# A change to a kernel

A Trainium2 kernel in raw Bass for eight cores. Each change is traced through the code before it is run; then its result is given, and at the end why.

## The inputs

From the reference program:

~~~python
D_MODEL = 1024
BATCH = 8
SEQ = 4096
DEPTH = 1
HEAD_DIM = 64
DIL_GROUPS = ((128, 1), (512, 4), (2048, 16))
DIL_HEADS = 4
DIL_WIDTH = len(DIL_GROUPS) * DIL_HEADS * HEAD_DIM
DIL_OUT = DIL_HEADS * HEAD_DIM
SWA_Q_HEADS = 16
SWA_KV_HEADS = 2
SWA_REP = SWA_Q_HEADS // SWA_KV_HEADS
SWA_WINDOW = 128
SWA_Q_WIDTH = SWA_Q_HEADS * HEAD_DIM
SWA_KV_WIDTH = SWA_KV_HEADS * HEAD_DIM
N_ALIBI_HEADS = SWA_Q_HEADS + len(DIL_GROUPS) * DIL_HEADS
ATTN_BLOCK = 128
SPLIT_SIZES = (DIL_WIDTH, DIL_WIDTH, DIL_WIDTH, SWA_Q_WIDTH, SWA_KV_WIDTH, SWA_KV_WIDTH, D_MODEL, D_MODEL)
SPLIT_POINTS = tuple(sum(SPLIT_SIZES[:i + 1]) for i in range(len(SPLIT_SIZES) - 1))
IN_COLS = sum(SPLIT_SIZES)
N_EXPERTS = 32
TOP_K = 4
D_FF = 1024
SWIGLU_LIMIT = 7.0
SWIGLU_ALPHA = 1.702
MOE_BLOCK = 128
LN_EPS = 1e-5
DEEPNORM_ALPHA = (2 * DEPTH) ** 0.25
DEEPNORM_BETA = (8 * DEPTH) ** -0.25
NEG_INF = -1e30
def setup_inputs(seed: int = 0) -> dict:
    key = jax.random.key(seed)
    ks = jax.random.split(key, 20)
    f32 = jnp.float32
    beta = DEEPNORM_BETA
    col_scale = jnp.concatenate([
        jnp.ones((2 * DIL_WIDTH,), f32), jnp.full((DIL_WIDTH,), beta, f32),
        jnp.ones((SWA_Q_WIDTH + SWA_KV_WIDTH,), f32), jnp.full((SWA_KV_WIDTH,), beta, f32),
        jnp.ones((2 * D_MODEL,), f32)])
    nrm = lambda k, shape: jax.random.normal(k, shape, f32)
    return {
        "x": nrm(ks[0], (BATCH, SEQ, D_MODEL)),
        "w_in": nrm(ks[1], (DEPTH, D_MODEL, IN_COLS)) * (D_MODEL ** -0.5) * col_scale,
        "sinks": 0.5 * nrm(ks[2], (DEPTH, SWA_Q_HEADS)),
        "w_proj_a": nrm(ks[3], (DEPTH, DIL_OUT, D_MODEL)) * (DIL_OUT ** -0.5),
        "w_proj_b": nrm(ks[4], (DEPTH, SWA_Q_WIDTH, D_MODEL)) * (SWA_Q_WIDTH ** -0.5),
        "w_out": nrm(ks[5], (DEPTH, D_MODEL, D_MODEL)) * (D_MODEL ** -0.5) * beta,
        "ln1_g": 1.0 + 0.05 * nrm(ks[6], (DEPTH, D_MODEL)),
        "ln1_b": 0.02 * nrm(ks[7], (DEPTH, D_MODEL)),
        "router_w": nrm(ks[8], (DEPTH, D_MODEL, N_EXPERTS)) * (D_MODEL ** -0.5),
        "router_b": 0.01 * nrm(ks[9], (DEPTH, N_EXPERTS)),
        "w_gate": nrm(ks[10], (DEPTH, N_EXPERTS, D_MODEL, D_FF)) * (D_MODEL ** -0.5),
        "b_gate": 0.02 * nrm(ks[11], (DEPTH, N_EXPERTS, D_FF)),
        "w_up": nrm(ks[12], (DEPTH, N_EXPERTS, D_MODEL, D_FF)) * (D_MODEL ** -0.5),
        "b_up": 0.02 * nrm(ks[13], (DEPTH, N_EXPERTS, D_FF)),
        "w_down": nrm(ks[14], (DEPTH, N_EXPERTS, D_FF, D_MODEL)) * (D_FF ** -0.5) * beta,
        "b_down": 0.02 * nrm(ks[15], (DEPTH, N_EXPERTS, D_MODEL)),
        "ln2_g": 1.0 + 0.05 * nrm(ks[16], (DEPTH, D_MODEL)),
        "ln2_b": 0.02 * nrm(ks[17], (DEPTH, D_MODEL)),
    }
~~~

## The kernel

This version passes the check below. Parts that the changes do not touch are left out, as marked.

~~~python
import numpy as np
from contextlib import ExitStack
import concourse.bass as bass
import concourse.mybir as mybir
from concourse.bass_utils import run_bass_kernel_spmd
F32 = mybir.dt.float32
BF16 = mybir.dt.bfloat16
I32 = mybir.dt.int32
U32 = mybir.dt.uint32
AF = mybir.ActivationFunctionType
ALU = mybir.AluOpType
AX = mybir.AxisListType
S = 4096
D = 1024
NT = S // 128
NCORES = 8
ALPHA = 2.0 ** 0.25
LN_EPS = 1e-5
NEG = -1.0e30
NE = 32
CAP = 640
NB = CAP // 128
SG = CAP // 2
NSLOT = NE * CAP
# ... lines 25 to 28 left out
DIL = [1, 1, 4, 16]
def host_consts():
    ident = np.eye(128, dtype=np.float32)
# ... lines 32 to 34 left out
    for m, (maxd, scale) in enumerate(MASKS):
# ... lines 36 to 45 left out
def acc_count(bu):
    na = 0
# ... lines 48 to 50 left out
class Own:
    def __init__(self, sem):
        self.sem, self.n = sem, 0
    def mark(self, inst):
        inst.then_inc(self.sem, 1)
        self.n += 1
def build():
# ... lines 58 to 60 left out
    ident_d = nc.dram_tensor("ident", [128, 128], F32, kind="ExternalInput").ap()
# ... lines 62 to 66 left out
    wpa_d = nc.dram_tensor("w_proj_a", [256, D], F32, kind="ExternalInput").ap()
    wpb_d = nc.dram_tensor("w_proj_b", [D, D], F32, kind="ExternalInput").ap()
    wo_d = nc.dram_tensor("w_out", [D, D], F32, kind="ExternalInput").ap()
    lnp_d = nc.dram_tensor("lnp", [128, 4 * D], F32, kind="ExternalInput").ap()
    rw_d = nc.dram_tensor("router_w", [D, 32], F32, kind="ExternalInput").ap()
    rb_d = nc.dram_tensor("rb", [128, 32], F32, kind="ExternalInput").ap()
    cst_d = nc.dram_tensor("cst", [128, 320], F32, kind="ExternalInput").ap()
    wgate_d = nc.dram_tensor("w_gate", [32, D, D], F32, kind="ExternalInput").ap()
    wup_d = nc.dram_tensor("w_up", [32, D, D], F32, kind="ExternalInput").ap()
    wdown_d = nc.dram_tensor("w_down", [32, D, D], F32, kind="ExternalInput").ap()
    bgu_d = nc.dram_tensor("bgu", [128, 512], F32, kind="ExternalInput").ap()
# ... lines 78 to 84 stand in the diff
            return st.enter_context(nc.sbuf_tensor("sb_" + name, shape, dt))
        def ps(name, shape, dt, st=es):
            return st.enter_context(nc.psum_tensor("ps_" + name, shape, dt))
        def sem(name):
            return es.enter_context(nc.semaphore(name))
# ... lines 90 to 93 left out
        ident = sb("ident", [128, 128], F32)
        identb = sb("identb", [128, 128], BF16)
# ... lines 96 to 98 left out
        idx_all = sb("idx_all", [128, NT * 4], I32)
        gate_all = sb("gate_all", [128, NT * 4], F32)
        cst = sb("cst", [128, 320], F32)
        utri, ones_f, iota_e, ebase = cst[:, 0:128], cst[:, 128:256], cst[:, 256:288], cst[:, 288:320]
        pX = ExitStack()
        xT = sb("xT", [128, 8, S], BF16, pX)
        v_own = Own(sem("v_own"))
# ... lines 106 to 113 left out
        def sp_0(e):
            e.dma_start(out=ident[:], in_=ident_d).then_inc(d_ident, 16)
# ... lines 116 to 150 left out
        with ExitStack() as p1:
            QT = [sb("QT%d" % i, [128, S], BF16, p1) for i in range(2)]
# ... lines 153 to 177 left out
        def pool_1(e):
# ... lines 179 to 183 left out
            for ji, (g, p) in enumerate(JOBS):
                par = ji % 2
# ... lines 186 to 199 left out
        def pe_1(e):
# ... lines 201 to 227 left out
            for ji, (g, p) in enumerate(JOBS):
                par, r, n0 = ji % 2, DIL[g], first_group(ji)
# ... lines 230 to 279 left out
        def evac_to(n):
# ... lines 281 to 289 left out
            dst = QT[ji % 2] if k < 8 else KTd
# ... lines 291 to 295 left out
        def act_1(e):
            for ji, (g, p) in enumerate(JOBS):
                r = DIL[g]
                nbs = NT // r
                for n in range(0 if ji == 0 else first_group(ji), first_group(ji) + (8 if g == 0 else 24), 2):
                    e.wait_ge(s1_pj, n + 1)
                    dst, src = evac_to(n)
# ... lines 303 to 322 left out
        def dve_1(e):
            for ji, (g, p) in enumerate(JOBS):
# ... lines 325 to 327 left out
                for n in range(1 if ji == 0 else first_group(ji) + 1, first_group(ji) + (8 if g == 0 else 24), 2):
                    e.wait_ge(s1_pj, n + 1)
                    dst, src = evac_to(n)
# ... lines 331 to 333 left out
                for qb in range(NT + 1):
# ... lines 335 to 345 left out
                    if qb >= 1 and (qb - 1) % 2 == 1 and g != 1:
                        bu = (32 * ji + qb - 1) // 2
                        e.wait_ge(s1_pv, 2 * bu + 2)
                        if g == 0:
                            b4, half = (bu % 16) // 2, bu % 2
                            si, hs = b4 % 2, slice(half * 256, half * 256 + 256)
# ... lines 352 to 395 left out
        with ExitStack() as p2:
            wg = sb("wg", [128, 8, 2048], BF16, p2)
# ... lines 398 to 405 left out
            sg = sb("sg", [128, 2048], F32, p2)
# ... lines 407 to 413 left out
            stats = sb("stats", [128, 12], F32, p2)
            mv = sb("mv", [128, 8], F32, p2)
            lg = sb("lg", [128, 32], F32, p2)
            top8 = sb("top8", [128, 8], F32, p2)
            idx8 = sb("idx8", [128, 8], U32, p2)
            idxf = sb("idxf", [128, 8], F32, p2)
            negmax = sb("negmax", [128, 1], F32, p2)
            e4 = sb("e4", [128, 4], F32, p2)
            s4 = sb("s4", [128, 2], F32, p2)
            mask = sb("mask", [128, 32], F32, p2)
# ... lines 424 to 431 stand in the diff
        F, CT, CL = B[0:5], B[5:7], B[7]
        d_c2, d_w2, d_x2 = sem("d_c2"), sem("d_w2"), sem("d_x2")
        d_oT = [sem("d_oT%d" % i) for i in range(2)]
# ... lines 435 to 437 left out
        s2_rt, s2_lg, s2_ps = sem("s2_rt"), sem("s2_lg"), sem("s2_pos")
        s2_sg, s2_mTa, s2_yTa, s2_sq, s2_na, s2_yb, s2_e4 = (sem("s2_" + n) for n in
                                                           ("sg", "mTa", "yTa", "sqrt", "na", "ybf", "e4"))
# ... lines 441 to 447 stand in the diff
                            in_=w_in_v[:, :, C_GA + n4 * 512:C_GA + (n4 + 1) * 512]).then_inc(d_w2, 16)
            e.dma_start(out=wpa[:], in_=wpa_d.rearrange("(c p) d -> p c d", p=128)).then_inc(d_w2, 16)
            for hf in range(2):
                hs = slice(hf * 512, (hf + 1) * 512)
                e.dma_start(out=wpb[:, :, hs], in_=wpb_d.rearrange("(c p) d -> p c d", p=128)[:, :, hs]).then_inc(d_w2, 16)
                e.dma_start(out=wo[:, :, hs], in_=wo_d.rearrange("(c p) d -> p c d", p=128)[:, :, hs]).then_inc(d_w2, 16)
        def sp_2w(e):
            e.dma_start(out=cst[:], in_=cst_d).then_inc(d_c2, 16)
            e.dma_start(out=rw[:], in_=rw_d.rearrange("(dc p) e -> p dc e", p=128)).then_inc(d_c2, 16)
            e.dma_start(out=rb[:], in_=rb_d).then_inc(d_c2, 16)
            e.dma_start(out=ln1[:].rearrange("p a d -> p (a d)"), in_=lnp_d[:, 0:2048]).then_inc(d_c2, 16)
        def weights_2(e):
# ... lines 460 to 466 stand in the diff
                        e.wait_ge(s2_p, 4 * (a - 1))
                    e.dma_start(out=oTt[a % 2][:], in_=oT_d[:, :, ts].rearrange("c p t -> p c t")).then_inc(d_oT[a % 2], 16)
# ... lines 469 to 480 stand in the diff
                    n4 = half * 2 + n2
                    if half == 0 and n2 == 0:
                        if a >= 1:
                            e.wait_ge(s2_mTv, a)
                    elif half == 0:
# ... lines 486 to 489 left out
                    for dc in range(8):
# ... lines 491 to 493 left out
            def proj(a, which):
                nck, w_, c0 = (2, wpa, 8) if which == 0 else (8, wpb, 0)
                for hf in range(2):
# ... lines 497 to 500 left out
                    else:
                        e.wait_ge(s2_m, 4 * a + 1 + hf)
# ... lines 503 to 506 left out
            def tail(a):
                for hf in range(2):
                    e.wait_ge(s2_m1, 2 * a + 1 + hf)
# ... lines 510 to 514 left out
                    for c4 in range(4):
                        c = hf * 4 + c4
                        m = e.transpose(out=F[(4, 0)[hf]][:, c4 * 128:(c4 + 1) * 128], in_=m1[:, c * 128:(c + 1) * 128],
                                        identity=ident[:])
# ... lines 519 to 521 left out
                for hf in range(2):
                    e.wait_ge(s2_m, 4 * a + 3 + hf)
# ... lines 524 to 527 left out
            def router_tr(c):
                e.wait_ge(s2_y, c + 1)
# ... lines 530 to 532 left out
                for hf in range(2):
                    for c4 in range(4):
                        k = hf * 4 + c4
                        m = e.transpose(out=CT[hf][:, c4 * 128:(c4 + 1) * 128], in_=y32s[c % 2][:, k * 128:(k + 1) * 128],
                                        identity=ident[:])
                    m.then_inc(s2_rt, 1)
            def logits(c):
                e.wait_ge(s2_yTa, c + 1)
                e.wait_ge(s2_yTv, c + 1)
                if c >= 1:
                    e.wait_ge(s2_clr, c)
                for dc in range(8):
                    m = e.matmul(out=CL[:, 0:32], lhsT=yT[:, dc, :], rhs=rw[:, dc, :], start=(dc == 0), stop=(dc == 7))
                m.then_inc(s2_lg, 1)
# ... lines 547 to 553 stand in the diff
                if a < NT:
                    gates(a, 0)
                    proj(a, 0)
# ... lines 557 to 561 left out
                    logits(c)
                if a < NT:
                    proj(a, 1)
# ... lines 565 to 570 stand in the diff
                a, b, c = s_, s_ - 1, s_ - 2
                if 0 <= b < NT:
                    e.wait_ge(s2_var, b + 1)
                    e.activation(out=mv[:, 2:3], in_=mv[:, 2:3], func=AF.Sqrt).then_inc(s2_sq, 1)
                if a < NT:
                    for n4 in range(2):
# ... lines 577 to 579 left out
                        e.activation(out=sg[:, n4 * 512:(n4 + 1) * 512], in_=F[n4][:], func=AF.Sigmoid).then_inc(s2_sg, 1)
                if c >= 0:
                    e.wait_ge(s2_rt, 2 * c + 1)
                    e.copy(out=yT[:, 0:4, :], in_=CT[0][:].rearrange("p (c t) -> p c t", c=4)).then_inc(s2_yTa, 1)
                if 0 <= b < NT:
                    e.wait_ge(s2_mv, b + 1)
                    e.wait_ge(s2_m1, 2 * b + 2)
                    e.activation(out=m2[:], in_=zts[b % 2][:], func=AF.Identity, scale=mv[:, 3:4],
                                 bias=mv[:, 4:5]).then_inc(s2_na, 1)
                    e.wait_ge(s2_y, b + 1)
                    if b >= 2:
                        e.wait_ge(d_xs2[b % 2], 64 * (b // 2))
                    e.copy(out=ybf[b % 2][:], in_=y32s[b % 2][:]).then_inc(s2_yb, 1)
                if a < NT:
                    for n4 in range(2, 4):
# ... lines 595 to 597 left out
                        e.activation(out=sg[:, n4 * 512:(n4 + 1) * 512], in_=F[n4 - 2][:], func=AF.Sigmoid).then_inc(s2_sg, 1)
                if c >= 0:
                    e.wait_ge(s2_top, c + 1)
                    e.activation(out=e4[:], in_=top8[:, 0:4], func=AF.Exp, bias=negmax[:, 0:1], scale=1.0,
                                 accum_out=s4[:, 0:1]).then_inc(s2_e4, 1)
# ... lines 603 to 605 left out
        def dve_2(e):
            def own(inst):
                v_own.mark(inst)
                e.wait_ge(v_own.sem, v_own.n)
            def ln_stats(b):
# ... lines 611 to 617 left out
                e.tensor_scalar(out=mv[:, 2:3], in0=mv[:, 1:2], scalar1=LN_EPS, scalar2=None, op0=ALU.add).then_inc(s2_var, 1)
                e.wait_ge(s2_sq, b + 1)
                own(e.reciprocal(out=mv[:, 3:4], in_=mv[:, 2:3]))
                e.scalar_tensor_tensor(out=mv[:, 4:5], in0=mv[:, 0:1], scalar=-1.0, in1=mv[:, 3:4],
                                       op0=ALU.mult, op1=ALU.mult).then_inc(s2_mv, 1)
            def gated(a, which):
                for hf in range(2):
                    hs = slice(hf * 512, (hf + 1) * 512)
                    e.wait_ge(s2_p, 4 * a + 2 * which + hf + 1)
                    e.wait_ge(s2_sg, 4 * a + 2 * which + hf + 1)
                    if which == 0:
                        if a >= 1:
                            e.wait_ge(s2_tr, 2 * a)
                        e.tensor_tensor(out=m1[:, hs], in0=F[2 + hf][:], in1=sg[:, hs], op=ALU.mult).then_inc(s2_m, 1)
                    else:
                        if a >= 1:
                            e.wait_ge(s2_y, a)
                        e.tensor_tensor(out=m2[:, hs], in0=F[2 + hf][:], in1=sg[:, 1024 + hf * 512:1536 + hf * 512],
                                        op=ALU.mult).then_inc(s2_m, 1)
            def choose(c):
                e.wait_ge(s2_lg, c + 1)
                own(e.tensor_tensor(out=lg[:], in0=CL[:, 0:32], in1=rb[:], op=ALU.add))
                own(e.max(out=top8[:], in_=lg[:]))
                own(e.max_index(out=idx8[:], in_max=top8[:], in_values=lg[:]))
                e.tensor_copy(out=idxf[:], in_=idx8[:])
                e.tensor_scalar(out=negmax[:], in0=top8[:, 0:1], scalar1=-1.0, scalar2=None, op0=ALU.mult).then_inc(s2_top, 1)
                e.tensor_scalar(out=mask[:], in0=lg[:], scalar1=top8[:, 3:4], scalar2=None, op0=ALU.is_ge).then_inc(s2_mask, 1)
# ... lines 645 to 665 stand in the diff
                a, b, c = s_, s_ - 1, s_ - 2
                if 0 <= b < NT:
                    ln_stats(b)
# ... lines 669 to 671 left out
                if 0 <= b < NT:
                    e.wait_ge(s2_na, b + 1)
                    e.tensor_tensor(out=m2[:], in0=m2[:], in1=ln1[:, 0, :], op=ALU.mult).then_inc(s2_gam, 1)
# ... lines 675 to 678 left out
                if a < NT:
# ... lines 680 to 683 left out
                    for hf in range(2):
                        hs = slice(hf * 512, (hf + 1) * 512)
                        e.wait_ge(s2_o, 2 * a + hf + 1)
                        if a >= 2:
                            e.wait_ge(s2_na, a - 1)
                        e.scalar_tensor_tensor(out=zts[a % 2][:, hs], in0=xres[:, hs], scalar=float(ALPHA), in1=F[2 + hf][:],
# ... lines 690 to 695 stand in the diff
            e.reg_mov(bc, NSLOT - 1)
            for s_ in range(NT + 2):
                a, b, c = s_, s_ - 1, s_ - 2
                if 0 <= b < NT:
                    e.wait_ge(s2_gam, b + 1)
                    if b >= 2:
                        e.wait_ge(d_y32[b % 2], 16 * (b // 2))
                        e.wait_ge(s2_rt, 2 * (b - 1))
                        e.wait_ge(s2_yb, b - 1)
                    e.tensor_tensor(out=y32s[b % 2][:], in0=m2[:], in1=ln1[:, 1, :], op=ALU.add).then_inc(s2_y, 1)
                if a < NT:
                    for hf in range(2):
                        hs = slice(hf * 512, (hf + 1) * 512)
                        e.wait_ge(s2_m, 4 * a + 3 + hf)
                        e.tensor_tensor(out=m1[:, hs], in0=m1[:, hs], in1=m2[:, hs], op=ALU.add).then_inc(s2_m1, 1)
                if c >= 0:
                    e.wait_ge(s2_idx, c + 1)
                    e.wait_ge(s2_yb, c + 1)
                    for k in range(4):
# ... lines 715 to 734 stand in the diff
            ysb = [sb("ysb%d" % i, [128, D], BF16, p4) for i in range(2)]
            pT = [ps("pT%d" % i, [128, 1024], BF16, p4) for i in range(2)]
# ... lines 737 to 778 stand in the diff
                par = e_ % 2
                e.wait_ge(s3_Te, (e_ + 1) * NB)
                e.wait_ge(d_wg[par], 32 * (e_ // 2 + 1))
                for n in range(16):
                    sgi, fc = n // 8, n % 8
                    ss, q = slice(sgi * SG, (sgi + 1) * SG), e_ * 16 + n
                    if q >= 2:
                        e.wait_ge(s3_gt, q - 1)
                    for dc in range(8):
                        m = e.matmul(out=pG[n % 2][:, 0:SG], lhsT=wgt[par][:, dc, fc * 128:(fc + 1) * 128],
                                     rhs=xsT[par][:, dc, ss], start=(dc == 0), stop=(dc == 7))
                    m.then_inc(s3_G, 1)
                    if n == 0:
                        e.wait_ge(d_wu[par], 32 * (e_ // 2 + 1))
                    if q >= 2:
                        e.wait_ge(s3_ub, q - 1)
                    for dc in range(8):
                        m = e.matmul(out=pU[n % 2][:, 0:SG], lhsT=wup[par][:, dc, fc * 128:(fc + 1) * 128],
                                     rhs=xsT[par][:, dc, ss], start=(dc == 0), stop=(dc == 7))
                    m.then_inc(s3_U, 1)
                if e_ + 1 < NE:
# ... lines 800 to 816 stand in the diff
                    n = e_ * NB + blk
                    e.wait_ge(s3_T, n + 1)
                    if e_ >= 2 and blk == 0:
# ... lines 820 to 857 stand in the diff
                    if n < 16:
                        col = e_ * 8 + n % 8
                        e.wait_ge(s3_G, q + 1)
                        if q >= 2:
# ... lines 862 to 990 stand in the diff
            pe_1(e)
            barrier(e, 2)
            pe_2(e)
# ... lines 994 to 999 stand in the diff
            act_1(e)
            barrier(e, 2)
# ... lines 1002 to 1016 left out
        def gpsimd(e):
            barrier(e, 1)
# ... lines 1019 to 1029 stand in the diff
            sp_1(e)
            barrier(e, 2)
            sp_2w(e)
# ... lines 1033 to 1045 left out
def kernel(**inputs):
# ... lines 1047 to 1051 left out
    ident, negd = host_consts()
# ... lines 1053 to 1059 left out
    bgu = np.concatenate([f("b_gate").reshape(32, 8, 128).transpose(2, 0, 1).reshape(128, 256),
# ... lines 1061 to 1078 left out
~~~

## The check

Each version is built for the chip and then run in the instruction-level simulator with its race detector on. The run must end, and the outputs must be finite and agree with the reference within bounds. A version can fail by a data race, a semaphore race, a deadlock, NaN or inf, wrong values, a read of memory that it has not written, or a refusal by the build. The simulator fills memory that was never written with NaN and refuses most reads of bytes that still belong to an earlier tile. The race detector takes semaphore waits and drains, with what follows from them, as order. Queue order serves between TensorE's matmuls and transposes, except in the row-tile case below; on another engine it does not order a compute instruction's write after an earlier compute instruction's read, whatever the distance. It also counts as data races, when nothing orders them, two engines on one PSUM bank and 32-partition quadrant, reads included; two matmuls from different row tiles of one tiling mode into one bank and quadrant; and two Pool instructions in which different Q7 cores both read or both write the same 16 partitions, the cores being counted from each operand's start partition. A wait on an engine's compute instruction covers its earlier compute instructions. Most reads of SBUF or PSUM bytes last written under another tensor's name are refused, padding included.

## Change 1, to the kernel above

~~~diff
--- before.py
+++ after.py
@@ -78,7 +78,9 @@
     bdn_d = nc.dram_tensor("b_down", [32, D], F32, kind="ExternalInput").ap()
     y32_d = nc.dram_tensor("y32_scratch", [S, D], F32, kind="ExternalOutput").ap()
     xs_d = nc.dram_tensor("xs_scratch", [NSLOT, D], BF16, kind="ExternalOutput").ap()
-    ys_d = nc.dram_tensor("ys_scratch", [NSLOT, D], BF16, kind="ExternalOutput").ap()
+    ys_d = nc.dram_tensor("ys_scratch", [NSLOT + 128, D], BF16, kind="ExternalOutput").ap()
+    gs_d = nc.dram_tensor("gs_scratch", [NSLOT, 1], F32, kind="ExternalOutput").ap()
+    gT_d = nc.dram_tensor("gT_scratch", [32, S], F32, kind="ExternalOutput").ap()
     es = ExitStack()
     with es:
         def sb(name, shape, dt, st=es):
@@ -424,8 +426,10 @@
             slotf = sb("slotf", [128, 32], F32, p2)
             ovf = sb("ovf", [128, 32], F32, p2)
             CNT = sb("CNT", [128, 32], F32, p2)
-            oh = sb("oh", [128, 32], F32, p2)
-            j32 = sb("j32", [128, 32], F32, p2)
+            oh4 = sb("oh4", [128, 4, 32], F32, p2)
+            j4 = sb("j4", [128, 4, 32], F32, p2)
+            gd = sb("gd", [128, 32], F32, p2)
+            gts = [sb("gts%d" % i, [32, 128], F32, p2) for i in range(2)]
             slotk = sb("slotk", [128, 4], F32, p2)
             okk = sb("okk", [128, 4], F32, p2)
             B = [ps("B%d" % i, [128, 512], F32, p2) for i in range(8)]
@@ -441,7 +445,9 @@
         s2_m, s2_mTv, s2_z, s2_var, s2_mv, s2_gam, s2_yTv = (sem("s2_" + n) for n in
                                                             ("m", "mTv", "z", "var", "mv", "gam", "yTv"))
         s2_top, s2_mask, s2_clr, s2_idx = sem("s2_top"), sem("s2_mask"), sem("s2_clr"), sem("s2_idx")
-        s2_m1, s2_y = sem("s2_m1"), sem("s2_y")
+        s2_m1, s2_y, s2_gd = sem("s2_m1"), sem("s2_y"), sem("s2_gd")
+        d_gs2, s2_gts = sem("d_gs2"), sem("s2_gts")
+        d_gts = [sem("d_gts%d" % i) for i in range(2)]
         def pool_2w(e):
             for n4 in range(4):
                 e.dma_start(out=wg[:, :, n4 * 512:(n4 + 1) * 512],
@@ -460,7 +466,10 @@
             e.wait_ge(d_w2, 16 * 9)
             e.wait_ge(d_c2, 16 * 4)
         def sp_2(e):
-            for a in range(NT + 1):
+            for a in range(NT + 4):
+                if a >= 4:
+                    e.wait_ge(s2_gts, a - 3)
+                    e.dma_start(out=gT_d[:, (a - 4) * 128:(a - 3) * 128], in_=gts[a % 2][:]).then_inc(d_gts[a % 2], 16)
                 if a < NT:
                     ts = slice(a * 128, (a + 1) * 128)
                     if a >= 2:
@@ -469,12 +478,13 @@
                     if a >= 1:
                         e.wait_ge(s2_z, 2 * a)
                     e.dma_start(out=xres[:], in_=x[ts, :]).then_inc(d_x2, 16)
-                if a >= 1:
+                if 1 <= a <= NT:
                     b = a - 1
                     e.wait_ge(s2_y, b + 1)
                     e.dma_start(out=y32_d[b * 128:(b + 1) * 128, :], in_=y32s[b % 2][:]).then_inc(d_y32[b % 2], 16)
             for i in range(2):
                 e.wait_ge(d_y32[i], 16 * 16)
+                e.wait_ge(d_gts[i], 16 * 16)
         def pe_2(e):
             def gates(a, half):
                 for n2 in range(2):
@@ -547,7 +557,11 @@
             def pos(c):
                 e.wait_ge(s2_mask, c + 1)
                 e.matmul(out=CL[:, 32:64], lhsT=utri, rhs=mask[:], start=True, stop=True)
-                e.matmul(out=CL[:, 64:96], lhsT=ones_f, rhs=mask[:], start=True, stop=True).then_inc(s2_ps, 1)
+                m = e.matmul(out=CL[:, 64:96], lhsT=ones_f, rhs=mask[:], start=True, stop=True)
+                if c >= 1:
+                    e.wait_ge(s2_gd, c)
+                    m = e.transpose(out=CL[0:32, 96:224], in_=gd[:], identity=ident[:])
+                m.then_inc(s2_ps, 1)
             weights_2(e)
             for s_ in range(NT + 2):
                 a, c = s_, s_ - 2
@@ -565,6 +579,9 @@
                     tail(a)
                 if c >= 0:
                     pos(c)
+            e.wait_ge(s2_clr, NT)
+            e.wait_ge(s2_gd, NT)
+            e.transpose(out=CL[0:32, 96:224], in_=gd[:], identity=ident[:]).then_inc(s2_ps, 1)
         def act_2(e):
             weights_2(e)
             for s_ in range(NT + 2):
@@ -645,21 +662,31 @@
             def place(c):
                 e.wait_ge(s2_ps, c + 1)
                 e.wait_ge(s2_e4, c + 1)
-                own(e.reciprocal(out=s4[:, 1:2], in_=s4[:, 0:1]))
+                e.reciprocal(out=s4[:, 1:2], in_=s4[:, 0:1])
+                if c >= 1:
+                    if c >= 3:
+                        e.wait_ge(d_gts[(c - 1) % 2], 16 * ((c - 1) // 2))
+                    e.tensor_copy(out=gts[(c - 1) % 2][:], in_=CL[0:32, 96:224]).then_inc(s2_gts, 1)
                 own(e.tensor_tensor(out=slotf[:], in0=CL[:, 32:64], in1=CNT[:], op=ALU.add))
                 e.tensor_tensor(out=CNT[:], in0=CL[:, 64:96], in1=CNT[:], op=ALU.add).then_inc(s2_clr, 1)
                 own(e.tensor_scalar(out=ovf[:], in0=slotf[:], scalar1=float(CAP), scalar2=1.0e6,
                                     op0=ALU.is_ge, op1=ALU.mult))
                 own(e.tensor_tensor(out=slotf[:], in0=slotf[:], in1=ebase, op=ALU.add))
                 own(e.tensor_tensor(out=slotf[:], in0=slotf[:], in1=ovf[:], op=ALU.add))
-                for k in range(4):
-                    own(e.tensor_scalar(out=oh[:], in0=iota_e, scalar1=idxf[:, k:k + 1], scalar2=None, op0=ALU.is_equal))
-                    own(e.tensor_tensor(out=j32[:], in0=oh[:], in1=slotf[:], op=ALU.mult))
-                    own(e.reduce_sum(out=slotk[:, k:k + 1], in_=j32[:], axis=AX.X))
-                own(e.tensor_scalar(out=okk[:], in0=slotk[:], scalar1=float(NSLOT), scalar2=None, op0=ALU.is_lt))
+                own(e.tensor_tensor(out=oh4[:], in0=iota_e.unsqueeze(1).to_broadcast([128, 4, 32]),
+                                    in1=idxf[:, 0:4].unsqueeze(2).to_broadcast([128, 4, 32]), op=ALU.is_equal))
+                own(e.tensor_tensor(out=j4[:], in0=oh4[:], in1=slotf[:].unsqueeze(1).to_broadcast([128, 4, 32]), op=ALU.mult))
+                own(e.reduce_sum(out=slotk[:], in_=j4[:], axis=AX.X))
+                e.tensor_scalar(out=okk[:], in0=slotk[:], scalar1=float(NSLOT), scalar2=None, op0=ALU.is_lt)
                 own(e.tensor_scalar(out=e4[:], in0=e4[:], scalar1=s4[:, 1:2], scalar2=None, op0=ALU.mult))
                 own(e.tensor_tensor(out=gate_all[:, c * 4:(c + 1) * 4], in0=e4[:], in1=okk[:], op=ALU.mult))
-                e.tensor_copy(out=idx_all[:, c * 4:(c + 1) * 4], in_=slotk[:]).then_inc(s2_idx, 1)
+                e.tensor_scalar(out=idx_all[:, c * 4:(c + 1) * 4], in0=slotk[:], scalar1=float(NSLOT), scalar2=None,
+                                op0=ALU.min).then_inc(s2_idx, 1)
+                own(e.tensor_tensor(out=j4[:], in0=oh4[:],
+                                    in1=gate_all[:, c * 4:(c + 1) * 4].unsqueeze(2).to_broadcast([128, 4, 32]), op=ALU.mult))
+                if c >= 1:
+                    e.wait_ge(s2_ps, c + 1)
+                e.reduce_sum(out=gd[:], in_=j4[:].rearrange("p k x -> p x k"), axis=AX.X).then_inc(s2_gd, 1)
             own(e.memset(CNT[:], 0.0))
             weights_2(e)
             for s_ in range(NT + 2):
@@ -690,6 +717,9 @@
                                                op0=ALU.mult, op1=ALU.add).then_inc(s2_z, 1)
                 if c >= 0:
                     place(c)
+            e.wait_ge(s2_ps, NT + 1)
+            e.wait_ge(d_gts[1], 16 * (NT // 2 - 1))
+            e.tensor_copy(out=gts[1][:], in_=CL[0:32, 96:224]).then_inc(s2_gts, 1)
         def pool_2(e):
             weights_2(e)
             bc = e.alloc_register("bc")
@@ -715,20 +745,25 @@
                         e.indirect_dma_start(
                             out=xs_d[:, :], out_offset=bass.IndirectOffsetOnAxis(ap=idx_all[:, c * 4 + k:c * 4 + k + 1], axis=0),
                             in_=ybf[c % 2][:, :], in_offset=None, bounds_check=bc, oob_is_err=False).then_inc(d_xs2[c % 2], 16)
+                    for k in range(4):
+                        e.indirect_dma_start(
+                            out=gs_d[:, :], out_offset=bass.IndirectOffsetOnAxis(ap=idx_all[:, c * 4 + k:c * 4 + k + 1], axis=0),
+                            in_=gate_all[:, c * 4 + k:c * 4 + k + 1], in_offset=None, bounds_check=bc,
+                            oob_is_err=False).then_inc(d_gs2, 16)
             for i in range(2):
                 e.wait_ge(d_xs2[i], 64 * 16)
-            return bc
+            e.wait_ge(d_gs2, 64 * NT)
         pX.close()
         with ExitStack() as p4:
             wgt = [sb("wgt%d" % i, [128, 8, D], BF16, p4) for i in range(2)]
             wup = [sb("wup%d" % i, [128, 8, D], BF16, p4) for i in range(2)]
             wdn = [sb("wdn%d" % i, [128, 8, D], BF16, p4) for i in range(2)]
-            bdr = [sb("bdr%d" % i, [1, D], BF16, p4) for i in range(2)]
             bgu = sb("bgu", [128, 512], F32, p4)
-            onesr = sb("onesr", [1, 128], BF16, p4)
-            xs = [sb("xs%d" % i, [128, D], BF16, p4) for i in range(2)]
+            zrow = sb("zrow", [128, D], BF16, p4)
+            xs = [sb("xs%d" % i, [128, NB, D], BF16, p4) for i in range(2)]
+            gsl = [sb("gsl%d" % i, [128, NB], F32, p4) for i in range(2)]
             xsT = [sb("xsT%d" % i, [128, 8, CAP], BF16, p4) for i in range(2)]
-            hT = [sb("hT%d" % i, [128, 8, CAP], BF16, p4) for i in range(2)]
+            hT = sb("hT", [128, 8, CAP], BF16, p4)
             gtt = [sb("gtt%d" % i, [128, SG], F32, p4) for i in range(2)]
             sgm = [sb("sgm%d" % i, [128, SG], F32, p4) for i in range(2)]
             ubt = [sb("ubt%d" % i, [128, SG], F32, p4) for i in range(2)]
@@ -737,42 +772,48 @@
             pG = [ps("pG%d" % i, [128, 512], F32, p4) for i in range(2)]
             pU = [ps("pU%d" % i, [128, 512], F32, p4) for i in range(2)]
             pY = [ps("pY%d" % i, [128, 512], F32, p4) for i in range(2)]
-        d_bgu = sem("d_bgu")
-        d_wg, d_wu, d_wd, d_bd = ([sem("d_%s%d" % (n, i)) for i in range(2)] for n in ("wg", "wu", "wd", "bd"))
+        d_bgu, d_zrow = sem("d_bgu"), sem("d_zrow")
+        d_wg, d_wu, d_wd = ([sem("d_%s%d" % (n, i)) for i in range(2)] for n in ("wg", "wu", "wd"))
         d_xs = [sem("d_xs%d" % i) for i in range(2)]
+        d_gsl = [sem("d_gsl%d" % i) for i in range(2)]
         d_ys = [sem("d_ys%d" % i) for i in range(2)]
         s3_T, s3_Te, s3_G, s3_U, s3_Y = sem("s3_T"), sem("s3_Te"), sem("s3_G"), sem("s3_U"), sem("s3_Y")
-        s3_gt, s3_sg, s3_ub, s3_cl, s3_gs, s3_h = (sem("s3_" + n) for n in ("gt", "sg", "ub", "cl", "gs", "h"))
-        s3_ya, s3_yv = sem("s3_ya"), sem("s3_yv")
+        s3_gt, s3_sg, s3_ub, s3_gs, s3_h = (sem("s3_" + n) for n in ("gt", "sg", "ub", "gs", "h"))
+        s3_ya, s3_zr = sem("s3_ya"), sem("s3_zr")
         def sp_3(e):
             e.dma_start(out=bgu[:], in_=bgu_d).then_inc(d_bgu, 16)
             def rows_in(e_):
-                for blk in range(NB):
-                    n = e_ * NB + blk
-                    if n >= 2:
-                        e.wait_ge(s3_T, n - 1)
-                    e.dma_start(out=xs[n % 2][:], in_=xs_d[n * 128:(n + 1) * 128, :]).then_inc(d_xs[n % 2], 16)
+                r0 = e_ * CAP
+                if e_ >= 2:
+                    e.wait_ge(s3_T, (e_ - 1) * NB)
+                e.dma_start(out=xs[e_ % 2][:], in_=xs_d[r0:r0 + CAP, :].rearrange("(n p) d -> p n d", p=128)).then_inc(d_xs[e_ % 2], 16)
+                if e_ >= 2:
+                    e.wait_ge(s3_ya, 2 * (e_ - 1) * NB)
+                e.dma_start(out=gsl[e_ % 2][:], in_=gs_d[r0:r0 + CAP, :].rearrange("(n p) o -> p (n o)", p=128),
+                            allow_slow_non_contiguous=True).then_inc(d_gsl[e_ % 2], 16)
             rows_in(0)
+            e.wait_ge(s3_zr, 1)
+            e.dma_start(out=ys_d[NSLOT:NSLOT + 128, :], in_=zrow[:]).then_inc(d_zrow, 16)
             for e_ in range(NE):
                 if e_ + 1 < NE:
                     rows_in(e_ + 1)
                 for blk in range(NB):
                     n = e_ * NB + blk
-                    e.wait_ge(s3_ya, n + 1)
-                    e.wait_ge(s3_yv, n + 1)
+                    e.wait_ge(s3_ya, 2 * n + 2)
                     e.dma_start(out=ys_d[n * 128:(n + 1) * 128, :], in_=ysb[n % 2][:]).then_inc(d_ys[n % 2], 16)
             for i in range(2):
                 e.wait_ge(d_ys[i], 16 * (NE * NB // 2))
+            e.wait_ge(d_zrow, 16)
         def pe_3(e):
             def turn(e_):
+                e.wait_ge(d_xs[e_ % 2], 16 * (e_ // 2 + 1))
                 for blk in range(NB):
                     n = e_ * NB + blk
-                    e.wait_ge(d_xs[n % 2], 16 * (n // 2 + 1))
                     if n >= 2:
                         e.wait_ge(s3_Te, n - 1)
                     for dc in range(8):
-                        m = e.transpose(out=pT[n % 2][:, dc * 128:(dc + 1) * 128], in_=xs[n % 2][:, dc * 128:(dc + 1) * 128],
-                                        identity=identb[:])
+                        m = e.transpose(out=pT[n % 2][:, dc * 128:(dc + 1) * 128],
+                                        in_=xs[e_ % 2][:, blk, dc * 128:(dc + 1) * 128], identity=identb[:])
                     m.then_inc(s3_T, 1)
             turn(0)
             for e_ in range(NE):
@@ -800,17 +841,15 @@
                     turn(e_ + 1)
                 e.wait_ge(s3_h, (e_ + 1) * 16)
                 e.wait_ge(d_wd[par], 32 * (e_ // 2 + 1))
-                e.wait_ge(d_bd[par], 16 * (e_ // 2 + 1))
                 for blk in range(NB):
                     n = e_ * NB + blk
                     for hf in range(2):
                         if n >= 1:
-                            e.wait_ge(s3_ya if hf == 0 else s3_yv, n)
+                            e.wait_ge(s3_ya, 2 * n - 1 + hf)
                         for fc in range(8):
-                            e.matmul(out=pY[hf][:], lhsT=hT[par][:, fc, blk * 128:(blk + 1) * 128],
-                                     rhs=wdn[par][:, fc, hf * 512:(hf + 1) * 512], start=(fc == 0), stop=False)
-                        e.matmul(out=pY[hf][:], lhsT=onesr[0:1, :], rhs=bdr[par][0:1, hf * 512:(hf + 1) * 512],
-                                 start=False, stop=True).then_inc(s3_Y, 1)
+                            m = e.matmul(out=pY[hf][:], lhsT=hT[:, fc, blk * 128:(blk + 1) * 128],
+                                         rhs=wdn[par][:, fc, hf * 512:(hf + 1) * 512], start=(fc == 0), stop=(fc == 7))
+                        m.then_inc(s3_Y, 1)
         def act_3(e):
             def turned(e_):
                 for blk in range(NB):
@@ -820,38 +859,38 @@
                         e.wait_ge(s3_U, (e_ - 1) * 16)
                     e.copy(out=xsT[e_ % 2][:, :, blk * 128:(blk + 1) * 128],
                            in_=pT[n % 2][:].rearrange("p (c t) -> p c t", c=8)).then_inc(s3_Te, 1)
-            e.wait_ge(d_bgu, 16)
             turned(0)
             for e_ in range(NE):
                 for n in range(16):
-                    q, col = e_ * 16 + n, e_ * 8 + n % 8
+                    q = e_ * 16 + n
                     e.wait_ge(s3_gt, q + 1)
                     if q >= 2:
                         e.wait_ge(s3_gs, q - 1)
                     e.activation(out=sgm[n % 2][:], in_=gtt[n % 2][:], func=AF.Sigmoid, scale=1.702).then_inc(s3_sg, 1)
-                    e.wait_ge(s3_U, q + 1)
-                    if q >= 2:
-                        e.wait_ge(s3_h, q - 1)
-                    e.activation(out=ubt[n % 2][:], in_=pU[n % 2][:, 0:SG], func=AF.Identity,
-                                 bias=bgu[:, 256 + col:256 + col + 1], scale=1.0).then_inc(s3_ub, 1)
                 if e_ + 1 < NE:
                     turned(e_ + 1)
+                e.wait_ge(d_gsl[e_ % 2], 16 * (e_ // 2 + 1))
                 for blk in range(NB):
                     n = e_ * NB + blk
-                    e.wait_ge(s3_Y, 2 * n + 1)
                     if n >= 2:
                         e.wait_ge(d_ys[n % 2], 16 * (n // 2))
-                    e.copy(out=ysb[n % 2][:, 0:512], in_=pY[0][:]).then_inc(s3_ya, 1)
+                    for hf in range(2):
+                        e.wait_ge(s3_Y, 2 * n + 1 + hf)
+                        e.activation(out=ysb[n % 2][:, hf * 512:(hf + 1) * 512], in_=pY[hf][:], func=AF.Copy,
+                                     scale=gsl[e_ % 2][:, blk:blk + 1]).then_inc(s3_ya, 1)
         def dve_3(e):
-            v_own.mark(e.memset(onesr[:], 1.0))
-            e.wait_ge(d_bgu, 16)
             def product(q):
                 n = q % 16
                 sgi, fc = n // 8, n % 8
-                e.wait_ge(s3_cl, q + 1)
                 e.wait_ge(s3_gs, q + 1)
-                e.scalar_tensor_tensor(out=hT[q // 16 % 2][:, fc, sgi * SG:(sgi + 1) * SG], in0=ubt[q % 2][:], scalar=1.0,
-                                       in1=gtt[q % 2][:], op0=ALU.add, op1=ALU.mult).then_inc(s3_h, 1)
+                if q >= 16 and n == 0:
+                    e.wait_ge(s3_Y, (q // 16) * NB * 2)
+                e.scalar_tensor_tensor(out=hT[:, fc, sgi * SG:(sgi + 1) * SG], in0=ubt[q % 2][:], scalar=-6.0,
+                                       in1=gtt[q % 2][:], op0=ALU.max, op1=ALU.mult).then_inc(s3_h, 1)
+            e.memset(zrow[:], 0.0).then_inc(s3_zr, 1)
+            e.wait_ge(d_bgu, 16)
+            v_own.mark(e.tensor_scalar(out=bgu[:, 256:512], in0=bgu[:, 256:512], scalar1=1.0, scalar2=None, op0=ALU.add))
+            e.wait_ge(v_own.sem, v_own.n)
             for e_ in range(NE):
                 for n in range(17):
                     q = e_ * 16 + n
@@ -862,129 +901,123 @@
                             e.wait_ge(s3_h, q - 1)
                         e.tensor_scalar(out=gtt[n % 2][:], in0=pG[n % 2][:, 0:SG], scalar1=bgu[:, col:col + 1], scalar2=7.0,
                                         op0=ALU.add, op1=ALU.min).then_inc(s3_gt, 1)
+                        e.wait_ge(s3_U, q + 1)
+                        e.tensor_scalar(out=ubt[n % 2][:], in0=pU[n % 2][:, 0:SG], scalar1=bgu[:, 256 + col:257 + col],
+                                        scalar2=8.0, op0=ALU.add, op1=ALU.min).then_inc(s3_ub, 1)
                     if n >= 1:
                         product(q - 1)
-                for blk in range(NB):
-                    n = e_ * NB + blk
-                    e.wait_ge(s3_Y, 2 * n + 2)
-                    if n >= 2:
-                        e.wait_ge(d_ys[n % 2], 16 * (n // 2))
-                    e.tensor_copy(out=ysb[n % 2][:, 512:1024], in_=pY[1][:]).then_inc(s3_yv, 1)
         def pool_3(e):
-            def load_expert(e_):
-                par = e_ % 2
-                if e_ >= 2:
-                    e.wait_ge(s3_Y, (e_ - 1) * NB * 2)
-                for dst, src, d in ((wgt, wgate_d, d_wg), (wup, wup_d, d_wu), (wdn, wdown_d, d_wd)):
-                    for hf in range(2):
-                        hs = slice(hf * 512, (hf + 1) * 512)
-                        e.dma_start(out=dst[par][:, :, hs],
-                                    in_=src[e_].rearrange("(dc p) f -> p dc f", p=128)[:, :, hs]).then_inc(d[par], 16)
-                e.dma_start(out=bdr[par][:], in_=bdn_d[e_:e_ + 1, :]).then_inc(d_bd[par], 16)
-            load_expert(0)
+            def load(e_, dst, src, d):
+                for hf in range(2):
+                    e.dma_start(out=dst[e_ % 2][:, hf * 4:(hf + 1) * 4, :],
+                                in_=src[e_].rearrange("(dc p) f -> p dc f", p=128)[:, hf * 4:(hf + 1) * 4, :]).then_inc(d[e_ % 2], 16)
+            for e_ in range(2):
+                load(e_, wgt, wgate_d, d_wg)
+                load(e_, wup, wup_d, d_wu)
+                load(e_, wdn, wdown_d, d_wd)
             for e_ in range(NE):
-                if e_ + 1 < NE:
-                    load_expert(e_ + 1)
                 for n in range(16):
                     q = e_ * 16 + n
-                    e.wait_ge(s3_ub, q + 1)
-                    e.tensor_scalar(out=ubt[n % 2][:], in0=ubt[n % 2][:], scalar1=7.0, scalar2=-7.0,
-                                    op0=ALU.min, op1=ALU.max).then_inc(s3_cl, 1)
                     e.wait_ge(s3_sg, q + 1)
                     e.tensor_tensor(out=gtt[n % 2][:], in0=gtt[n % 2][:], in1=sgm[n % 2][:], op=ALU.mult).then_inc(s3_gs, 1)
+                    if n == 2 and 1 <= e_ < NE - 1:
+                        e.wait_ge(s3_Y, e_ * NB * 2)
+                        load(e_ + 1, wdn, wdown_d, d_wd)
+                if e_ + 2 < NE:
+                    e.wait_ge(s3_U, (e_ + 1) * 16)
+                    load(e_ + 2, wgt, wgate_d, d_wg)
+                    load(e_ + 2, wup, wup_d, d_wu)
         with ExitStack() as p5:
             ln2 = sb("ln2", [128, 2, 1024], F32, p5)
-            G = [[sb("G%d_%d" % (k, i), [128, D], BF16, p5) for i in range(2)] for k in range(4)]
-            yr = [sb("yr%d" % i, [128, D], F32, p5) for i in range(2)]
-            acc = sb("acc5", [128, D], F32, p5)
-            z2 = sb("z2", [128, D], F32, p5)
+            bdn = sb("bdn", [32, D], F32, p5)
+            gT = sb("gT", [32, S], F32, p5)
+            G = [sb("G%d" % i, [128, 4, D], BF16, p5) for i in range(3)]
+            yr = [sb("yr%d" % i, [128, D], F32, p5) for i in range(3)]
+            z2 = [sb("z2_%d" % i, [128, D], F32, p5) for i in range(2)]
             tn = sb("tn", [128, D], F32, p5)
             ot = [sb("ot%d" % i, [128, D], F32, p5) for i in range(2)]
             stats2 = sb("stats2", [128, 12], F32, p5)
-            mv2 = sb("mv2", [128, 8], F32, p5)
-        d_ln2 = sem("d_ln2")
-        d_yr = [sem("d_yr%d" % i) for i in range(2)]
-        d_G = [[sem("d_G%d_%d" % (k, i)) for i in range(2)] for k in range(4)]
+            mv2 = [sb("mv2_%d" % i, [128, 4], F32, p5) for i in range(2)]
+            pZ = [ps("pZ%d" % i, [128, 1024], F32, p5) for i in range(2)]
+        d_ln2, d_bdn = sem("d_ln2"), sem("d_bdn")
+        d_yr = [sem("d_yr%d" % i) for i in range(3)]
+        d_G = [sem("d_G%d" % i) for i in range(3)]
         d_out = [sem("d_out%d" % i) for i in range(2)]
-        s4_zero, s4_acc, s4_z, s4_var, s4_sq, s4_mv, s4_na, s4_gam, s4_o = (
-            sem("s4_" + n) for n in ("zero", "acc", "z", "var", "sqrt", "mv", "na", "gam", "o"))
+        s4_sum, s4_z, s4_var, s4_sq, s4_o = (sem("s4_" + n) for n in ("sum", "z", "var", "sqrt", "o"))
         def sp_4(e):
             e.dma_start(out=ln2[:].rearrange("p a d -> p (a d)"), in_=lnp_d[:, 2048:4096]).then_inc(d_ln2, 16)
-            for i in range(NT + 1):
+            e.dma_start(out=bdn[:], in_=bdn_d).then_inc(d_bdn, 16)
+            e.dma_start(out=gT[:], in_=gT_d).then_inc(d_bdn, 16)
+            for i in range(NT + 2):
                 if i < NT:
-                    if i >= 2:
-                        e.wait_ge(s4_z, i - 1)
-                    e.dma_start(out=yr[i % 2][:], in_=y32_d[i * 128:(i + 1) * 128, :]).then_inc(d_yr[i % 2], 16)
-                if i >= 1:
-                    j = i - 1
+                    if i >= 3:
+                        e.wait_ge(s4_z, i - 2)
+                    e.dma_start(out=yr[i % 3][:], in_=y32_d[i * 128:(i + 1) * 128, :]).then_inc(d_yr[i % 3], 16)
+                if i >= 2:
+                    j = i - 2
                     e.wait_ge(s4_o, j + 1)
                     e.dma_start(out=out[j * 128:(j + 1) * 128, :], in_=ot[j % 2][:]).then_inc(d_out[j % 2], 16)
             for i in range(2):
                 e.wait_ge(d_out[i], 16 * 16)
-        def pool_4(e, bc):
-            for k in range(4):
-                for i in range(2):
-                    m = e.memset(G[k][i][:], 0.0)
-            m.then_inc(s4_zero, 1)
-            e.wait_ge(s4_zero, 1)
-            e.wait_ge(d_ln2, 16)
-            for i in range(NT + 1):
-                if i < NT:
-                    if i >= 2:
-                        e.wait_ge(s4_acc, i - 1)
+        def pool_4(e):
+            bz = e.alloc_register("bz")
+            e.reg_mov(bz, NSLOT)
+            for i in range(NT):
+                if i >= 3:
+                    e.wait_ge(s4_sum, i - 2)
+                for k in range(4):
+                    e.indirect_dma_start(
+                        out=G[i % 3][:, k, :], out_offset=None, in_=ys_d[:, :],
+                        in_offset=bass.IndirectOffsetOnAxis(ap=idx_all[:, i * 4 + k:i * 4 + k + 1], axis=0),
+                        bounds_check=bz, oob_is_err=False).then_inc(d_G[i % 3], 16)
+        def pe_4(e):
+            e.wait_ge(d_bdn, 32)
+            for i in range(NT):
+                if i >= 2:
+                    e.wait_ge(s4_z, i - 1)
+                for hf in range(2):
+                    e.matmul(out=pZ[i % 2][:, hf * 512:(hf + 1) * 512], lhsT=gT[:, i * 128:(i + 1) * 128],
+                             rhs=bdn[:, hf * 512:(hf + 1) * 512], start=True, stop=False)
+                    if hf == 0:
+                        e.wait_ge(d_G[i % 3], 64 * (i // 3 + 1))
                     for k in range(4):
-                        e.indirect_dma_start(
-                            out=G[k][i % 2][:, :], out_offset=None, in_=ys_d[:, :],
-                            in_offset=bass.IndirectOffsetOnAxis(ap=idx_all[:, i * 4 + k:i * 4 + k + 1], axis=0),
-                            bounds_check=bc, oob_is_err=False).then_inc(d_G[k][i % 2], 16)
-                if i >= 1:
-                    j = i - 1
-                    e.wait_ge(s4_gam, j + 1)
-                    if j >= 2:
-                        e.wait_ge(d_out[j % 2], 16 * (j // 2))
-                    e.tensor_tensor(out=ot[j % 2][:], in0=tn[:], in1=ln2[:, 1, :], op=ALU.add).then_inc(s4_o, 1)
+                        m = e.matmul(out=pZ[i % 2][:, hf * 512:(hf + 1) * 512], lhsT=identb[:],
+                                     rhs=G[i % 3][:, k, hf * 512:(hf + 1) * 512], start=False, stop=(k == 3))
+                m.then_inc(s4_sum, 1)
         def dve_4(e):
             def own(inst):
                 v_own.mark(inst)
                 e.wait_ge(v_own.sem, v_own.n)
+            def finish(i):
+                mv = mv2[i % 2]
+                e.wait_ge(s4_sq, i + 1)
+                e.reciprocal(out=mv[:, 2:3], in_=mv[:, 3:4])
+                own(e.scalar_tensor_tensor(out=tn[:], in0=z2[i % 2][:], scalar=mv[:, 0:1], in1=ln2[:, 0, :],
+                                           op0=ALU.subtract, op1=ALU.mult))
+                if i >= 2:
+                    e.wait_ge(d_out[i % 2], 16 * (i // 2))
+                e.scalar_tensor_tensor(out=ot[i % 2][:], in0=tn[:], scalar=mv[:, 2:3], in1=ln2[:, 1, :],
+                                       op0=ALU.mult, op1=ALU.add).then_inc(s4_o, 1)
             e.wait_ge(d_ln2, 16)
             for i in range(NT):
-                for k in range(4):
-                    e.wait_ge(d_G[k][i % 2], 16 * (i // 2 + 1))
-                    g = gate_all[:, i * 4 + k:i * 4 + k + 1]
-                    if k == 0:
-                        own(e.tensor_scalar(out=acc[:], in0=G[0][i % 2][:], scalar1=g, scalar2=None, op0=ALU.mult))
-                    elif k < 3:
-                        own(e.scalar_tensor_tensor(out=acc[:], in0=G[k][i % 2][:], scalar=g, in1=acc[:],
-                                                   op0=ALU.mult, op1=ALU.add))
-                    else:
-                        e.scalar_tensor_tensor(out=acc[:], in0=G[k][i % 2][:], scalar=g, in1=acc[:],
-                                               op0=ALU.mult, op1=ALU.add).then_inc(s4_acc, 1)
-                e.wait_ge(s4_acc, i + 1)
-                e.wait_ge(d_yr[i % 2], 16 * (i // 2 + 1))
-                if i >= 1:
-                    e.wait_ge(s4_na, i)
-                e.scalar_tensor_tensor(out=z2[:], in0=yr[i % 2][:], scalar=float(ALPHA), in1=acc[:],
+                mv = mv2[i % 2]
+                e.wait_ge(s4_sum, i + 1)
+                e.wait_ge(d_yr[i % 3], 16 * (i // 3 + 1))
+                e.scalar_tensor_tensor(out=z2[i % 2][:], in0=yr[i % 3][:], scalar=float(ALPHA), in1=pZ[i % 2][:],
                                        op0=ALU.mult, op1=ALU.add).then_inc(s4_z, 1)
                 e.wait_ge(s4_z, i + 1)
-                e.bn_stats(out=stats2[:, 0:6], in_=z2[:, 0:512])
-                own(e.bn_stats(out=stats2[:, 6:12], in_=z2[:, 512:1024]))
-                own(e.bn_aggr(out=mv2[:, 0:2], in_=stats2[:, 0:12]))
-                e.tensor_scalar(out=mv2[:, 2:3], in0=mv2[:, 1:2], scalar1=LN_EPS, scalar2=None, op0=ALU.add).then_inc(s4_var, 1)
-                e.wait_ge(s4_sq, i + 1)
-                own(e.reciprocal(out=mv2[:, 3:4], in_=mv2[:, 2:3]))
-                e.scalar_tensor_tensor(out=mv2[:, 4:5], in0=mv2[:, 0:1], scalar=-1.0, in1=mv2[:, 3:4],
-                                       op0=ALU.mult, op1=ALU.mult).then_inc(s4_mv, 1)
-                e.wait_ge(s4_na, i + 1)
-                e.tensor_tensor(out=tn[:], in0=tn[:], in1=ln2[:, 0, :], op=ALU.mult).then_inc(s4_gam, 1)
+                e.bn_stats(out=stats2[:, 0:6], in_=z2[i % 2][:, 0:512])
+                own(e.bn_stats(out=stats2[:, 6:12], in_=z2[i % 2][:, 512:1024]))
+                own(e.bn_aggr(out=mv[:, 0:2], in_=stats2[:, 0:12]))
+                e.tensor_scalar(out=mv[:, 2:3], in0=mv[:, 1:2], scalar1=LN_EPS, scalar2=None, op0=ALU.add).then_inc(s4_var, 1)
+                if i >= 1:
+                    finish(i - 1)
+            finish(NT - 1)
         def act_4(e):
             for i in range(NT):
+                mv = mv2[i % 2]
                 e.wait_ge(s4_var, i + 1)
-                e.activation(out=mv2[:, 2:3], in_=mv2[:, 2:3], func=AF.Sqrt).then_inc(s4_sq, 1)
-                e.wait_ge(s4_mv, i + 1)
-                if i >= 1:
-                    e.wait_ge(s4_o, i)
-                e.activation(out=tn[:], in_=z2[:], func=AF.Identity, scale=mv2[:, 3:4], bias=mv2[:, 4:5]).then_inc(s4_na, 1)
+                e.activation(out=mv[:, 3:4], in_=mv[:, 2:3], func=AF.Sqrt).then_inc(s4_sq, 1)
         def tensor(e):
             pe_0(e)
             barrier(e, 1)
@@ -994,6 +1027,7 @@
             barrier(e, 3)
             pe_3(e)
             barrier(e, 4)
+            pe_4(e)
         def scalar(e):
             act_0(e)
             barrier(e, 1)
@@ -1019,11 +1053,11 @@
             pool_1(e)
             barrier(e, 2)
             pool_2w(e)
-            bc = pool_2(e)
+            pool_2(e)
             barrier(e, 3)
             pool_3(e)
             barrier(e, 4)
-            pool_4(e, bc)
+            pool_4(e)
         def sync(e):
             sp_0(e)
             barrier(e, 1)
~~~

### Trace

1. The diff, in order.
 - DRAM: `ys_d` gains 128 rows; new `gs_d` [20480,1] and `gT_d` [32,4096].
 - Phase 2 buffers: `oh4`, `j4`, `gd`, `gts` replace `oh`, `j32`. Semaphores `s2_gd`, `s2_gts`, `d_gs2`, `d_gts` are added.
 - `sp_2` stores `gts` and runs NT+4 trips. `pos` adds a transpose into `CL[0:32, 96:224]`, with one more after the loop.
 - `place`: one-hot over four choices at once, clamped index, `gd`. `pool_2` scatters gates.
 - Phase 3: `xs` loaded per expert, `gsl`, single `hT`, `zrow`, up bias and clamp on VectorE, output scaled on ScalarE, weights prefetched further ahead.
 - Phase 4: gather into `G` (3 buffers), sum on TensorE in `pZ`, LayerNorm tail split into `finish`, output from VectorE.

2. Does the `gd` transpose race on bank CL? `pos(c)` waits `s2_gd` for c. Before it, `logits(c)` waits `s2_clr` for c, whose instruction follows the `gts` copy of `place(c-1)`, so that read is over. `place(c)` reads after `s2_ps` c+1. The last transpose waits `s2_clr` 32 and `s2_gd` 32, making `s2_ps` 33, which the trailing copy awaits. Shape [128,32] to [32,128], fp32. Closed.

3. `gts` reuse: for tile t=c-1 the wait is 16*(t//2). At t=2 it is 16, at t=30 it is 240; the trailing t=31 waits 16*15=240. Each count equals the earlier stores of that parity. `sp_2` trip a=4 waits `s2_gts` 1 (tile 0, made in `place(1)` at s_=3); a=35 waits 32, supplied by the trailing copy. Trip a needs only work of s_=a-1 there, so no cycle forms. The closing counts are 16 stores per parity.

4. Dropped `own` calls in `place`. The reciprocal into `s4` is followed by an owned `slotf` op, whose wait covers it before the multiply by `s4`. `okk` is covered by the owned `e4` op. `j4`, read by the `gd` reduction, is rewritten in the next `place` after the owned ops of `choose`; for `gd`, `s2_ps` c+1 covers the PE read. Closed.

5. Indices: an overflow becomes min(…, 20480). `pool_2` has bound NSLOT-1, so 20480 is skipped; `pool_4` has bound NSLOT, so it reads row 20480, stored from `zrow` after `s3_zr`, with `d_zrow` awaited before the barrier. The gate scatter waits `s2_idx`, issued after `gate_all` is written. Slots of `gs_d` without a token are read into `gsl` unwritten by any printed line; they scale only rows that no index gathers. Whether `xs_d` is filled beforehand is in left-out lines. A residual risk on initial contents, not a finding.

6. Phase 3 counts. `rows_in(2)` waits `s3_T` 5 and `s3_ya` 10, all of expert 0; the stores of expert 0 were issued already, so SP cannot block itself. ScalarE evacuation n, hf waits `s3_Y` 2n+1+hf; TensorE reuses `pY[hf]` after `s3_ya` 2n-1+hf, the matching evacuation. `ysb` waits 16*(n//2), and SP waits 2n+2. Consistent.

7. Single `hT`: `product(16)` waits `s3_Y` 10, after all reads for expert 0; TensorE reads after `s3_h` 16(e+1). `ubt` and `gtt` rewrites follow `s3_h` q-1. Arithmetic: bias+1, min 8, max -6 equals the old clamp to ±7 plus one. Only VectorE reads `bgu` now, after the in-place add is awaited. Closed.

8. Weights: `wgt`/`wup` e+2 load after `s3_U` 16(e+1). `wdn` e+1 loads at trip e after `s3_Y` 10e, for e=1..30, giving experts 2..31. Each load is two DMAs, matching 32*(e//2+1). No cycle, since the matmuls awaited do not depend on the later load.

9. Space in phase 3: weights 96 KiB, `xs` 20, `xsT` 20, `hT` 10, the rest about 16: far below 208 KiB. Phase 4 is about 84 KiB and 4 PSUM banks. Phase 2 grows under 2.5 KiB; its total cannot be formed.

10. Phase 4 gather and sum. `pool_4` trip 3 waits `s4_sum` 1, so `G[0]` is free. TensorE waits `d_G` 64*(i//3+1), a full count, as the Trainium skill's DMA page requires. `pZ[i%2]` is rewritten after `s4_z` i-1, VectorE's read of i-2; the two `pZ` tensors lie in different banks. The K=32 and K=128 matmuls are not two row tiles of one mode. The bias through `gT` uses gates already multiplied by `okk`. Closed.

11. `finish` with one `tn` buffer. Its lines: `own(e.scalar_tensor_tensor(out=tn[:], ...))`, then `e.scalar_tensor_tensor(out=ot[i % 2][:], in0=tn[:], ...).then_inc(s4_o, 1)`. The second, a read of `tn`, is not awaited inside `finish`. What precedes the next write of `tn`? Middle trip i=10: `finish(9)` ends; trip 11 issues `z2` with `s4_z` and then `e.wait_ge(s4_z, 12)`, a VectorE instruction after the `ot` op of tile 9, so its completion covers that read before `finish(10)` writes. Closed for the loop.

12. The last trip: i=31 calls `finish(30)`, whose final instruction reads `tn`. Directly after the loop comes `finish(NT - 1)`, i=31: `e.wait_ge(s4_sq, 32)`, reciprocal on `mv2[1]`, then the write of `tn`. Does `s4_sq` 32 cover the read? ScalarE raises it after `s4_var` 32, whose instruction was issued before `finish(30)`, so nothing after it is covered. The reciprocal is not awaited. `d_out[1]` is awaited only after the `tn` write, and concerns tile 29. SP and Pool bring no further wait. So the tile-31 write of `tn` and the tile-30 read have only VectorE queue order between them, which the check does not take as order for a write after a read.

13. Other phase 4 reuse: `z2[i%2]` last read in an owned op a trip earlier; `mv[:, 3:4]` rewritten by ScalarE after `s4_var`; `mv[:, 2:3]` overwritten after `s4_sq`. These close.

14. Weighing: the unordered `tn` pair at the last two tiles is present on every schedule. The contents of unused `gs_d` slots are a lesser doubt, confined to rows never gathered. Values and counts elsewhere agree. The forecast is a data race on `tn` between `finish(30)` and `finish(31)`.

Verdict before the run: it fails with a data race (chance of passing: 8 in 100).

### Result

The version failed with a data race.

~~~text
RaceCondition: Single-core race (core 0)
READ(sb_ubt0) without proper synchronization with prior op WRITE(sb_ubt0) which is DVE instruction #2779, but this READ is only synchronized with DVE instructions through #2778.
Prior Instruction I-41117 : DVE TensorScalarPtr out=[dt.float32@sb_ubt0_set:[[320, 128], [1, 320]]] in=[dt.float32@ps_pU0_set:[[512, 128], [1, 320]], dt.float32@sb_bgu_set+256:[[512, 128], [1, 1]], 8] op0=AluOpType.add reverse0=False op1=AluOpType.min reverse1=False apply_transpose=False is_tensor_scalar_addr=False is_scalar_tensor_tensor=False is_tensor_tensor_scan=False negate_second_output=False  update:S[s3_ub]++1
Current Instruction I-41123 : DVE TensorScalarPtr out=[dt.bfloat16@sb_hT_set:[[5120, 128], [1, 320]]] in=[dt.float32@sb_ubt0_set:[[320, 128], [1, 320]], -6, dt.float32@sb_gtt0_set:[[320, 128], [1, 320]]] op0=AluOpType.max reverse0=False op1=AluOpType.mult reverse1=False apply_transpose=False is_tensor_scalar_addr=False is_scalar_tensor_tensor=True is_tensor_tensor_scan=False negate_second_output=False  update:S[s3_h]++1
~~~

## Trying a fix

The READ of `sb_ubt0` is `product`'s `scalar_tensor_tensor`; the prior WRITE, DVE instruction #2779, is the `tensor_scalar` from `pU0` that raises `s3_ub`. The READ is ordered only through #2778, evidently the gate `tensor_scalar` just before. `product(q)` waits `s3_gs` q+1, which follows `s3_sg` and `s3_gt` q+1. That chain starts before the `ubt` write. The change moved this write from ScalarE to VectorE and dropped the `s3_cl` wait that had covered it. The repair can await `s3_ub` q+1 before the product; placed in `product`, it still lets the gate chain and up bias overlap. The same slip, an unawaited VectorE predecessor, stands in `finish(31)`, as steps 11 and 12 found: the `tn` write can await `s4_o` 31, raised by `finish(30)`'s read.

~~~diff
--- before.py
+++ after.py
@@ -884,4 +884,5 @@
                 sgi, fc = n // 8, n % 8
                 e.wait_ge(s3_gs, q + 1)
+                e.wait_ge(s3_ub, q + 1)
                 if q >= 16 and n == 0:
                     e.wait_ge(s3_Y, (q // 16) * NB * 2)
@@ -992,4 +993,6 @@
                 mv = mv2[i % 2]
                 e.wait_ge(s4_sq, i + 1)
+                if i >= 1:
+                    e.wait_ge(s4_o, i)
                 e.reciprocal(out=mv[:, 2:3], in_=mv[:, 3:4])
                 own(e.scalar_tensor_tensor(out=tn[:], in0=z2[i % 2][:], scalar=mv[:, 0:1], in1=ln2[:, 0, :],
~~~

`s3_ub` q+1 is raised by the exact `ubt` write, issued before `product(q)`, so the wait closes the read and cannot block itself. `s4_o` i is raised by `finish(i-1)`, also issued earlier, and orders every `tn` reuse. Both are waits only: no count or space changes. What remains is a fault that the first one hid, such as unwritten slots of `gs_d` or a numerical difference in phase 4; the traced counts make these less likely. Chance of passing: 84 in 100.

The patched version passed the check.

The run bears out the cause: with `e.wait_ge(s3_ub, q + 1)` the reported race is gone and none follows, though nothing was run on a chip. The patch cures it and keeps the change. The `s4_o` wait was not tested alone. Only `finish(31)` needs it, since `s4_z` covers the earlier trips. There it also holds the reciprocal, which does not touch `tn`, behind tile 30's output. The printed code shows no other place to mend.

## Why change 1 failed

The rule, from the check and the message, is that VectorE queue order does not make a same-engine read safe. Before the change Pool's clamp stood between the ScalarE write of `ubt` and the read, and `e.wait_ge(s3_cl, q + 1)` awaited it.

The Trainium skill's VectorE page agrees, having measured stale reads, but one intervening op removed them. Here at least one op always lies between: two before an expert's first product, three before each of the next fourteen, one before the sixteenth. Those fourteen were ordered already: `e.wait_ge(s3_h, q - 1)`, met before the next gate op, awaits a product issued after the `ubt` write. Only the first and the sixteenth product of each expert lacked such a wait. Harm on a chip is unclear.

The trace in hindsight. The forecast was right, but by a wrong cause: step 12 named `tn`, while the message names `ubt0`.

Step 7 decided the miss: "`ubt` and `gtt` rewrites follow `s3_h` q-1 ... Closed." It tested rewrites and not the read of `ubt` after its write. Step 14 missed that phase 3's `product(0)` comes before its pair on `tn`, so it named the wrong race as the one to be met.

Step 12's pair does recount as unordered: `s4_sq` 32 follows `s4_var` 32, issued before `finish(30)`. No run reported it. The patched version orders it with `e.wait_ge(s4_o, i)`, but as both waits went in together, no run shows that the check would have stopped there.

The passing run settles step 5's doubt about unused `gs_d` slots for the simulator.

To carry over. When a buffer's writer moves onto the engine that reads it and the old handoff wait goes, check that a remaining wait covers that very write, not just one issued before it on the same engine.
